# A change to a kernel

A Trainium2 kernel in raw Bass. Each change is traced through the code before it is run; then its result is given, and at the end why.

## The inputs

From the reference program:

~~~python
D_MODEL = 1024
BATCH = 1
SEQ = 2048
DEPTH = 1
F32 = jnp.float32
EPS = 1e-6
N_MEM = 256
D_MIX = D_MODEL
D_A = D_MIX // 4
D_B = D_MIX // 4
D_C = D_MIX // 4
D_D = D_MIX - D_A - D_B - D_C
HG_HEADS = 4
HG_DK = D_A // HG_HEADS
HG_DV = D_A // HG_HEADS
HG_CHUNK = 64
LRU_BLOCKS = 4
LRU_BW = D_B // LRU_BLOCKS
LRU_CONV = 4
LRU_C = 8.0
S5_GROUP = 16
S5_GROUPS = D_C // S5_GROUP
S5_STATE = 64
RW_HEADS = 4
RW_HD = D_D // RW_HEADS
RW_DECAY_LORA = 32
RW_A_LORA = 32
RW_G_LORA = 64
RW_LN_EPS = 64e-5
P_D = 3 * D_D + RW_DECAY_LORA + RW_A_LORA + RW_G_LORA
XA_HEADS = 4
XA_HD = D_MODEL // XA_HEADS
D_FF = 2816
FFN_CONV = 3
IN_SIZES = (D_A, D_A, D_A, D_A, D_B, D_B, D_C, P_D)
P_IN = sum(IN_SIZES)
IN_SPLITS = tuple(int(v) for v in np.cumsum(IN_SIZES)[:-1])
RW_SPLITS = tuple(int(v) for v in np.cumsum((D_D, D_D, D_D, RW_DECAY_LORA, RW_A_LORA, RW_G_LORA))[:-1])
kernel_name = 'hymba_style_hgrn2_rglru_s5_rwkv7_hybrid'
~~~

The reference program's inputs, by name, type and shape:

~~~text
x: float32 [1, 2048, 1024]
mem: float32 [1, 256, 1024]
lb_param: float32 [1, 256]
mix_norm: float32 [1, 1024]
w_in: float32 [1, 1024, 2688]
w_out: float32 [1, 1024, 1024]
hg_norm: float32 [1, 256]
lru_conv_w: float32 [1, 4, 256]
lru_conv_b: float32 [1, 256]
lru_wa: float32 [1, 4, 64, 64]
lru_ba: float32 [1, 4, 64]
lru_wx: float32 [1, 4, 64, 64]
lru_bx: float32 [1, 4, 64]
lru_lam: float32 [1, 4, 64]
lru_norm: float32 [1, 256]
s5_a_re: float32 [1, 16, 64]
s5_a_im: float32 [1, 16, 64]
s5_log_dt: float32 [1, 16]
s5_b_re: float32 [1, 16, 64, 16]
s5_b_im: float32 [1, 16, 64, 16]
s5_c_re: float32 [1, 16, 16, 64]
s5_c_im: float32 [1, 16, 16, 64]
s5_d: float32 [1, 256]
s5_w_glu: float32 [1, 256, 256]
s5_b_glu: float32 [1, 256]
s5_norm: float32 [1, 256]
rw_mu: float32 [1, 896]
rw_w0: float32 [1, 256]
rw_w_up: float32 [1, 32, 256]
rw_a0: float32 [1, 256]
rw_a_up: float32 [1, 32, 256]
rw_g_up: float32 [1, 64, 256]
rw_k_k: float32 [1, 256]
rw_k_a: float32 [1, 256]
rw_r_k: float32 [1, 4, 64]
rw_ln_g: float32 [1, 256]
rw_ln_b: float32 [1, 256]
xa_norm: float32 [1, 1024]
xa_mem_norm: float32 [1, 1024]
xa_wq: float32 [1, 1024, 1024]
xa_wkv: float32 [1, 1024, 2048]
xa_wo: float32 [1, 1024, 1024]
ffn_norm: float32 [1, 1024]
ffn_w_up: float32 [1, 1024, 5632]
ffn_conv_w: float32 [1, 3, 5632]
ffn_conv_b: float32 [1, 5632]
ffn_w_down: float32 [1, 2816, 1024]
final_norm: float32 [1024]
~~~

## The kernel

This version passes the check below. Parts that the changes do not touch are left out, as marked.

~~~python
from contextlib import ExitStack
import concourse.bass as bass
import numpy as np
from concourse import mybir
F32 = mybir.dt.float32
F32R = mybir.dt.float32r
I32 = mybir.dt.int32
ALU = mybir.AluOpType
ACT = mybir.ActivationFunctionType
AX_X = mybir.AxisListType.X
P = 128
SEQ, D_MODEL, N_MEM = 2048, 1024, 256
# ... lines 13 to 37 left out
    def __init__(self, sem, n=1, unit=1, seed=0):
        self.sem, self.n, self.unit, self.seed = sem, n, unit, seed
    def at(self, p, k=None, back=0):
        k = self.n if k is None else k + 1
        return self.sem, p * (self.n * self.unit) + ((self.seed - back) * self.n + k) * self.unit
    def seed_by(self, engine):
        engine.sem_inc(self.sem, self.seed * self.n * self.unit)
class Own:
    def __init__(self, engine, sem, p=0, n=0):
        self.engine, self.sem, self.p, self.n, self.k = engine, sem, p, n, 0
    def done(self, instruction, signal=None, k=0):
        if signal is None:
            instruction.then_inc(self.sem, 1)
            self.k += 1
            self.engine.wait_ge(self.sem, self.p * self.n + self.k)
        else:
            instruction.then_inc(signal.sem, 1)
            self.engine.wait_ge(*signal.at(self.p, k))
    def check(self):
        assert self.k == self.n, f"{self.k} instructions of its own in a pass, {self.n} were said"
def load_constants(nc, ctx, mixers, D):
    def sb(name, shape, dt=F32):
        return ctx.enter_context(nc.sbuf_tensor(name, shape, dt))
# ... lines 61 to 69 left out
    C = {"prm": prm, "ident": cst[:, 0:P], "headones": cst[:, P:2 * P], "ones": cst[:, 2 * P:3 * P], "reset": cst[:, 3 * P:],
         "pair_mask": masks[:, 0:2 * P].rearrange("p (m n) -> p m n", m=2),
         "level_mask": masks[:, 2 * P:].rearrange("p (m n) -> p m n", n=HD),
         "lora": lora, "lru_w": lru_w, "loaded": sem("constants_loaded"), "loaded_n": 5 * 16,
         "prepared": sem("constants_prepared")}
# ... lines 75 to 84 left out
    own_a, own_v = sem("prep_act_own"), sem("prep_dve_own")
    with nc.Block() as block:
        @block.sync
        def _(sp):
            for dst, src in ((prm[:], D["prm"]), (cst[:], D["cst"]), (masks[:], D["masks"]), (lora[:], D["lora"]),
                             (lru_w[:], D["lru_w"])):
                sp.dma_start(dst, src).then_inc(C["loaded"], 16)
        @block.scalar
        def _(act):
            own = Own(act, own_a)
            act.wait_ge(C["loaded"], C["loaded_n"])
            own.done(act.activation(d[5], cols("lru_lam", G2), ACT.Abs))
            own.done(act.activation(d[5], d[5], ACT.Exp, scale=-1.0))
            own.done(act.activation(d[5], d[5], ACT.Ln, bias=1.0))
        @block.vector
        def _(dve):
            own = Own(dve, own_v)
            dve.wait_ge(C["loaded"], C["loaded_n"])
            own.done(dve.memset(d[7], 0.0))
            own.done(dve.tensor_scalar(d[6], cols("lru_lam", G2), -1.0, 0.0, ALU.mult, ALU.max))
            dve.wait_ge(own_a, 3)
            own.done(dve.tensor_tensor(d[6], d[6], d[5], ALU.add))
            own.done(dve.tensor_scalar(d[0], d[6], -LRU_C, None, ALU.mult))
            own.done(dve.tensor_scalar(d[1], d[6], LRU_C, None, ALU.mult))
            own.done(dve.tensor_tensor(d[3], cols("lb_param", G2), cols("lb_param", G2), ALU.subtract))
            own.done(dve.tensor_scalar(d[3], d[3], 0.0, None, ALU.max))
            own.done(dve.tensor_scalar(d[2], d[3], -1.0, 1.0, ALU.mult, ALU.add))
            own.done(dve.tensor_scalar(d[4], cols("rw_k_a", G2), -1.0, 1.0, ALU.mult, ALU.add))
            dve.memset(d[7], 0.0).then_inc(C["prepared"], 1)
    return C
def project_and_prepare(nc, ctx, D, C):
    with ExitStack() as mem:
        def sb(name, shape, dt=F32):
            return mem.enter_context(nc.sbuf_tensor(name, shape, dt))
        def bank(name, shape):
            return mem.enter_context(nc.psum_tensor(name, shape, F32))
        def sig(name, n=1, unit=1, seed=0):
            return Signal(nc.alloc_semaphore(name), n, unit, seed)
# ... lines 123 to 170 left out
        block = mem.enter_context(nc.Block())
# ... lines 172 to 229 left out
        def _(pool):
            def run(p, has_next):
                for n in range(NF):
                    pool.wait_ge(*w_high_ready.at(p, n))
                    pool.tensor_tensor(w_low[:, n % WR], w_ring[:, n % WR], w_high[:, n % WR], ALU.subtract).then_inc(w_split.sem, 1)
            blocks(nc.gpsimd.Fori, run)
# ... lines 236 to 310 left out
        def _(act):
# ... lines 312 to 328 left out
            def run(p, has_next):
# ... lines 330 to 386 left out
                for t in range(G2):
                    last = act.activation(T["ag"][:, t], T["ag"][:, t], ACT.Ln, bias=1.0, scale=C["lb"][:, t:t + 1])
# ... lines 389 to 421 left out
        def _(dve):
# ... lines 423 to 432 left out
            def scale_block(p):
# ... lines 434 to 436 left out
                for j in range(CB):
                    last = dve.tensor_scalar(x_t[:, j], x_t[:, j], rstd[:, j:j + 1], None, ALU.mult)
# ... lines 439 to 446 left out
            def run(p, has_next):
# ... lines 448 to 457 left out
                for t in range(G2):
                    dve.wait_ge(*proj_out.at(p, 7 + t))
                    xc = T["xc"][:, t]
                    last = LRU_TAPS - 1
# ... lines 462 to 531 left out
                own.done(dve.tensor_scalar(T["inv"][:, 0], aux_v[:], 1.0 / (G2 * P), EPS, ALU.mult, ALU.add), vaux_out, 6)
                dve.wait_ge(*b_root.at(p))
                own.done(dve.reciprocal(T["inv"][:, 0], T["inv"][:, 0]))
# ... lines 535 to 538 left out
            mean_square(0)
# ... lines 540 to 546 stand in the diff
        def bank(name, shape):
            return mem.enter_context(nc.psum_tensor(name, shape, F32))
        def sig(name, n=1, unit=1, seed=0):
            return Signal(nc.alloc_semaphore(name), n, unit, seed)
# ... lines 551 to 595 left out
        loaded = [sig(f"loaded{u}", 2, 16) for u in range(2)]
# ... lines 597 to 610 left out
        rhs_done, rhs_ready, sa_done, sa_ready, ds_done = (sig(n) for n in (
# ... lines 612 to 618 stand in the diff
            return slice(q * HD, (q + 1) * HD)
        def slot(q, t):
            return q * G2 + t
        def head(q, t):
            return slice((t * 2 + q) * HD, (t * 2 + q + 1) * HD)
        def heads(mask, n):
            return mask.broadcast_to([P, H, n])
# ... lines 626 to 630 left out
        def _(sp):
            for s in stored:
                s.seed_by(sp)
            def load(p, u):
                at = bass.ds(p, 1)
                for dst, src in ((feats[u][:], D["scan"][at, :, 0:len(SCAN) - 1]), (cs[u][:, :, 1:], D["scan"][at, :, len(SCAN) - 1])):
                    names = " ".join("bcd"[:len(src.shape) - 2])
                    sp.dma_start(dst, src.rearrange(f"a p {names} -> (a p) {names}")).then_inc(loaded[u].sem, 16)
            def load_v(p, u):
                at = bass.ds(p, 1)
                for dst, src in ((va[u][:], D["va"][at]), (vd[u][:], D["vd"][at])):
                    sp.dma_start(dst, src.rearrange("a p b -> (a p) b")).then_inc(v_loaded[u].sem, 16)
            def run(i, k, u, steps, has_b):
# ... lines 644 to 648 left out
                    load(i + 3, 1 - u)
# ... lines 650 to 657 stand in the diff
        @block.gpsimd
        def _(pool):
# ... lines 660 to 663 left out
            def prepare(p, k, u):
                pool.wait_ge(*loaded[u].at(k))
                q, kk, cum = feats[u][:, Q], feats[u][:, K], feats[u][:, CUM]
                for part in PARTS:
                    for m in part:
# ... lines 669 to 672 left out
                        last = pool.tensor_tensor(x1, c1, middle, ALU.subtract)
                    last.then_inc(exponents.sem, 1)
                for n, part in enumerate(PARTS):
                    pool.wait_ge(*exp_a.at(p, n))
                    for m in part:
# ... lines 678 to 680 left out
                        last = pool.tensor_tensor(x1, x1, q1, ALU.mult)
                last.then_inc(halves_ready.sem, 1)
# ... lines 683 to 692 left out
                    prepare(i + 2, k + 1, u)
# ... lines 694 to 699 stand in the diff
            for s in (cx_out, tok_out, oy_out, diag_out):
                s.seed_by(act)
            def prepare_d(p, u):
                act.wait_ge(*mids.at(p))
                s = small[u]
                for t in range(G2):
                    act.activation(e_from[u][:, t], cs[u][:, t], ACT.Exp, bias=s[:, 0, t:t + 1], scale=DECAY)
                    act.activation(e_to[u][:, t], cs[u][:, t, 1:], ACT.Exp, bias=s[:, 1, t:t + 1], scale=-DECAY)
                act.activation(s[:, 3], s[:, 1], ACT.Exp)
                act.activation(s[:, 4], s[:, 2], ACT.Exp, scale=DECAY).then_inc(exp_d.sem, 1)
            def prepare_a(p, u):
# ... lines 711 to 714 left out
                act.activation(small[u][:, 5], cum[:, :, TC - 1], ACT.Exp).then_inc(exp_qk.sem, 1)
            def exp_halves(p, u, n):
                act.wait_ge(*exponents.at(p, n))
                at = slice(0, 3) if n == 0 else slice(3, NL)
                act.activation(halves[u][:, at], halves[u][:, at], ACT.Exp).then_inc(exp_a.sem, 1)
# ... lines 720 to 724 left out
            def run(i, k, u, steps, has_b):
                n, v = i + 1, 1 - u
                has_a, has_prep = steps > 0, steps > 1
# ... lines 728 to 731 left out
                if has_b:
                    act.wait_ge(*rhs_done.at(i))
                    act.activation(rhs[:].rearrange("p (q t) n -> p q (t n)", q=2), ps_t[:, :, 2 * G2 * HD:3 * G2 * HD], ACT.Copy,
                                   scale=-1.0).then_inc(rhs_ready.sem, 1)
# ... lines 736 to 738 left out
                for level in range(NI - 1):
# ... lines 740 to 743 left out
                    if level == 0 and has_b:
                        act.wait_ge(*scored_a.at(i, 1))
                        for j in range(2):
                            last = act.activation(scores_a[u][rows(j), :, rows(j)], diag_a[rows(j)], ACT.Copy)
# ... lines 748 to 754 left out
                    if level == 2 and has_prep:
                        act.wait_ge(*loaded[u].at(k + 1))
# ... lines 757 to 760 left out
                if has_a:
# ... lines 762 to 764 left out
                    for j in range(2):
                        last = act.activation(inv[v][rows(j), :, rows(j)].rearrange("p (g t) n -> p g t n", g=2),
                                              ps_g[rows(j), :, 2 * P:3 * P].rearrange("p g (t n) -> p g t n", t=G2), ACT.Copy)
                    last.then_inc(inv_out.sem, 1)
# ... lines 769 to 772 left out
                    act.activation(kc_tok[v][:].rearrange("p t n -> p (t n)"), ps_k[:, 1, 0:G2 * TC], ACT.Copy).then_inc(tok_out.sem, 1)
# ... lines 774 to 779 stand in the diff
            exp_halves(0, 0, 1)
# ... lines 781 to 784 left out
        def _(dve):
            start = Own(dve, own["start"])
            dve.wait_ge(C["prepared"], 1)
            zeros = [x[u][:] for u in range(2) for x in (state_a, state_d, scores_a, scores_d, inv)]
            for x in (*zeros, diag_a[:], cs[0][:, :, 0:1], cs[1][:, :, 0:1]):
                last = dve.memset(x, 0.0)
            start.done(last)
            dve.wait_ge(C["loaded"], C["loaded_n"])
# ... lines 793 to 795 left out
            def prepare_mid(p, k, u):
                dve.wait_ge(*loaded[u].at(k))
# ... lines 798 to 844 left out
            def run(i, k, u, steps, has_b):
                n, v = i + 1, 1 - u
                has_a, has_prep = steps > 0, steps > 1
                def multiply(level):
                    for g in range(2):
                        dve.wait_ge(*y_done.at(n, 2 * level + g))
                        dve.tensor_tensor(w[:, g], eye.broadcast_to([P, G2, HD]), ps_g[:, g, 0:P].rearrange("p (t n) -> p t n", t=G2),
                                          ALU.subtract).then_inc(w_ready.sem, 1)
# ... lines 853 to 868 left out
                if has_b and has_a:
                    state_steps(i, u)
                if has_a:
# ... lines 872 to 877 stand in the diff
                    if has_b:
                        dve.wait_ge(*out_done.at(i))
# ... lines 880 to 885 stand in the diff
                    start_inverse(n + 1)
                if has_a:
# ... lines 888 to 890 left out
                    hold(*scored_a.at(n, 0))
# ... lines 892 to 897 stand in the diff
            iterations(run)
        @block.tensor
        def _(pe):
            pe.wait_ge(C["loaded"], C["loaded_n"])
# ... lines 902 to 976 left out
            def right_sides(i, k, u):
# ... lines 978 to 982 left out
                for t in range(G2):
                    for q in range(2):
                        pe.matmul(to(q, t), scores_d[u][:, KPK, slot(q, t)], vd[u][:, head(q, t)], start=t == 0, stop=False,
                                  skip_group_check=True)
# ... lines 987 to 1028 left out
            def run(i, k, u, steps, has_b):
                n, v = i + 1, 1 - u
                has_a, has_prep = steps > 0, steps > 1
# ... lines 1032 to 1084 left out
                if has_prep:
                    first_kinds(n + 1, u)
# ... lines 1087 to 1125 stand in the diff
        gate = sb("gate", [P, G2, SEQ])
        y_sub = u_sub[:].rearrange("p h (t c) -> p h t c", t=L)
        sq = u_g[:].rearrange("p g n -> p (g n)").rearrange("p (t n) -> p t n", t=G2)
# ... lines 1129 to 1137 stand in the diff
        v_done, v_out = sig("v_done", NBANK), sig("v_out", NBANK)
        m_ready, l_done, l_out = sig("m_ready", STEPS), sig("l_done", STEPS * NBANK), sig("l_out", STEPS * NBANK)
        y_done, y_out = sig("y_done5", NBANK), sig("y_out5", NBANK)
        yt_done, yt_out = sig("yt_done", NBANK), sig("yt_out", NBANK)
        glu_done, glu_out = sig("glu_done", NBANK), sig("glu_out", NBANK)
# ... lines 1143 to 1158 stand in the diff
                    sp.dma_start(D["late"][b * CB:(b + 1) * CB, :, len(LATE) - 1, t].rearrange("c p n -> p c n"),
                                 yt[:, t, b * TB:(b + 1) * TB].rearrange("p (c n) -> p c n", c=CB)).then_inc(stored.sem, 16)
# ... lines 1161 to 1174 stand in the diff
            for n in range(4):
                act.wait_ge(*wt_done.at(0, n))
                act.activation(w_in[:, 4 * n:4 * n + 4].rearrange("p g n -> p (g n)"), ps[:, 4 + n], ACT.Copy).then_inc(wt_out.sem, 1)
            for n in range(NBANK):
                act.wait_ge(*v_done.at(0, n))
                act.activation(h[:, 2 * n:2 * n + 2, 1:], ps[:, n].rearrange("p (g n) -> p g n", g=2), ACT.Copy).then_inc(v_out.sem, 1)
            for n in range(NBANK):
                half, g = n // 4, n % 4 * 4
                act.wait_ge(*y_done.at(0, n))
                act.activation(y_sub[:, half, :, g * GC:(g + 4) * GC].rearrange("p t (g c) -> p g t c", g=4),
                               ps[:, n].rearrange("p (g t c) -> p g t c", g=4, t=L), ACT.Gelu_apprx_tanh).then_inc(y_out.sem, 1)
            for n in range(NBANK):
                t, b = n // NB, n % NB
                act.wait_ge(*glu_done.at(0, n))
                act.activation(gate[:, t, b * TB:(b + 1) * TB], ps[:, n], ACT.Sigmoid, bias=col("s5_b_glu", t)).then_inc(glu_out.sem, 1)
# ... lines 1190 to 1196 left out
        @block.vector
# ... lines 1198 to 1260 stand in the diff
                    o_re, o_im = (re[:, L], im[:, L]) if n == 1 else (mr[:, (n - 1) % 2], mi[:, (n - 1) % 2])
                    times(s_re, s_im, o_re, o_im, o_re, o_im)
                c = coef[:, n % 2]
                for half in range(2):
                    r = slice(half * NP, (half + 1) * NP)
                    dve.tensor_copy(c[r, :, half], s_re[r])
                    last = ts(c[r, :, 1 - half], s_im[r], sign[r, 1:2], None, MUL)
                me.done(last)
# ... lines 1269 to 1274 left out
            for n in range(4):
                dve.wait_ge(*t_done.at(0, n))
                for g in range(4 * n, 4 * n + 4):
                    last = stt(taps[:, g], ident, d_skip[:, g:g + 1], ps[:, n, g % 4 * P:(g % 4 + 1) * P], MUL, ADD)
                last.then_inc(t_out.sem, 1)
            for n in range(STEPS):
# ... lines 1281 to 1283 left out
                for m in range(NBANK):
                    dve.wait_ge(*l_done.at(0, n * NBANK + m))
                    to = h[:, 2 * m:2 * m + 2, 1 + d:]
                    tt(to, to, ps[:, m].rearrange("p (g n) -> p g n", g=2)[:, :, 0:NS - d], ADD).then_inc(l_out.sem, 1)
            for n in range(NBANK):
                half, t, j = n // 4, n // 2 % 2, n % 2 * 4
                dve.wait_ge(*yt_done.at(0, n))
                to = yt[:, t].rearrange("p (h s l) -> p h l s", h=2, l=L)[:, half, j:j + 4]
                dve.tensor_copy(to, ps[:, n].rearrange("p (l s) -> p l s", l=4)).then_inc(yt_out.sem, 1)
            for n in range(NBANK):
# ... lines 1294 to 1297 left out
                tt(yt[:, t, at], yt[:, t, at], gate[:, t, at], MUL).then_inc(o_ready.sem, 1)
            for b in range(NB):
                at = slice(b * TB, (b + 1) * TB)
                dve.wait_ge(*n_done.at(0, b))
                ts(inv[:, at], ps[:, b], 1.0 / (G2 * P), EPS, MUL, ADD).then_inc(n_out.sem, 1)
            for b in range(NB):
                at = slice(b * TB, (b + 1) * TB)
                dve.wait_ge(*n_root.at(0, b))
                me.done(dve.reciprocal(inv[:, at], inv[:, at]))
                dve.wait_ge(*sq_ready.at(0, G2 * b + 1))
# ... lines 1308 to 1343 stand in the diff
                    mm = pe.transpose(ps[:, 4 + n, g % 4 * P:(g % 4 + 1) * P], w_p[:, g].rearrange("p s c -> p (s c)"), ident)
# ... lines 1345 to 1362 left out
            for n in range(NBANK):
                half, g0 = n // 4, n % 4 * 4
# ... lines 1365 to 1371 left out
            for n in range(NBANK):
                half, t, j = n // 4, n // 2 % 2, n % 2 * 4
                pe.wait_ge(*y_out.at(0, max(n, 4 * half + 3)))
                for k in range(4):
                    mm = pe.transpose(ps[:, n, k * P:(k + 1) * P], y_sub[:, half, j + k, t * P:(t + 1) * P], ident)
                mm.then_inc(yt_done.sem, 1)
# ... lines 1378 to 1383 stand in the diff
            for b in range(NB):
                pe.wait_ge(*glu_out.at(0, b))
                pe.wait_ge(*sq_ready.at(0, G2 * b + 1))
                for k in range(G2):
                    mm = pe.matmul(ps[:, b], ones, sq[:, k, b * TB:(b + 1) * TB], start=k == 0, stop=k == G2 - 1)
                mm.then_inc(n_done.sem, 1)
PASSES = ((0, 0), (0, 1), (1, 0))
def mix_out(nc, ctx, D, C):
    with ExitStack() as mem:
        def sb(name, shape, dt=F32):
            return mem.enter_context(nc.sbuf_tensor(name, shape, dt))
        def sig(name, n=1, unit=1, seed=0):
            return Signal(nc.alloc_semaphore(name), n, unit, seed)
# ... lines 1397 to 1413 left out
        loaded = [sig(f"m_loaded{u}", 3, 16) for u in range(2)]
# ... lines 1415 to 1417 left out
        S = {n: sig("m_" + n, 1, 1, seed) for n, seed in names.items()}
        h1_stored = sig("h1_stored", 1, 16)
        own_fin, own_pool, sp_hold = (sig("m_own_" + n).sem for n in ("fin", "pool", "hold"))
        block = mem.enter_context(nc.Block())
# ... lines 1422 to 1432 left out
        def _(sp):
# ... lines 1434 to 1468 left out
        def _(pe):
# ... lines 1470 to 1499 left out
        def _(pool):
            def finish(p, u):
                pool.wait_ge(*S["rstd"].at(p))
                o = whole[u][:, 0:G2]
                Own(pool, own_pool, p, 1).done(pool.tensor_tensor(o, oy[u][:, 0], head_var[:, 0], ALU.mult))
                pool.tensor_tensor(o, o, late[u][:, AG], ALU.mult).then_inc(S["o_mixed"].sem, 1)
            def parts(p, i, u, has_before, has_next, has_after):
                if has_next:
                    finish(p + 1, 1 - u)
            tiles(nc.gpsimd.Fori, parts, lambda: finish(0, 0))
        @block.scalar
        def _(act):
# ... lines 1512 to 1597 left out
def attend_memory(nc, ctx, D, C):
    with ExitStack() as mem:
        def sb(name, shape, dt=F32):
            return mem.enter_context(nc.sbuf_tensor(name, shape, dt))
        def sig(name, n=1, unit=1, seed=0):
            return Signal(nc.alloc_semaphore(name), n, unit, seed)
        MT = N_MEM // P
        KVT = 2 * KT
# ... lines 1606 to 1610 left out
        with ExitStack() as pre:
            def psb(name, shape):
                return pre.enter_context(nc.sbuf_tensor(name, shape, F32))
# ... lines 1614 to 1638 left out
                def _(sp):
                    sp.dma_start(m_t[:], D["mem"].rearrange("(j p) n -> p j n", p=P)).then_inc(m_in.sem, 16)
                    for n in range(NT):
                        if n >= NW:
                            sp.wait_ge(*multiplied(n - NW))
                        if n < KVT:
                            src = D["wkv"][n]
                        elif n < KVT + KT:
                            src = D["wq_t"][n - KVT]
                        else:
                            src = D["wo"][n - KVT - KT]
                        sp.dma_start(ring[:, n % NW], src).then_inc(w_in[n % NW].sem, 16)
                @block.scalar
                def _(act):
                    me = Own(act, own_a)
                    act.wait_ge(*m_in.at(0))
                    for j in range(MT):
                        me.done(act.activation(m_junk[:], m_t[:, j], ACT.Square, accum_out=m_sq[:, j:j + 1]),
                                *((m_sumsq,) if j == MT - 1 else ()))
                    act.wait_ge(*m_ms.at(0))
                    me.done(act.activation(m_sq[:], m_sq[:], ACT.Sqrt), m_root)
                    for n in range(KVT):
                        act.wait_ge(*kv_done.at(0, n))
                        act.activation(kv[:, n], ps[:, n % 4, 0:N_MEM], ACT.Copy).then_inc(kv_out.sem, 1)
                    for n in range(4 * XA_HEADS):
                        act.wait_ge(*vw_done.at(0, n))
                        h, j, half = n // 4, n // 2 % 2, n % 2
                        act.activation(val_w[0][:, h * MT + j, half * D_HALF:(half + 1) * D_HALF], ps[:, 4 + n % 4],
                                       ACT.Copy).then_inc(vw_high.sem, 1)
                @block.vector
                def _(dve):
                    me = Own(dve, own_v)
                    dve.wait_ge(*m_sumsq.at(0))
                    me.done(dve.tensor_scalar(m_sq[:], m_sq[:], 1.0 / D_MODEL, EPS, ALU.mult, ALU.add), m_ms)
                    dve.wait_ge(*m_root.at(0))
                    me.done(dve.reciprocal(m_sq[:], m_sq[:]))
                    for j in range(MT):
                        last = dve.tensor_scalar(m_t[:, j], m_t[:, j], m_sq[:, j:j + 1], None, ALU.mult)
                    last.then_inc(m_scaled.sem, 1)
                    for k in range(KT):
                        dve.wait_ge(*m_turned.at(0, k))
                        dve.tensor_scalar(mn[:, k], ps[:, k, 0:N_MEM], col("xa_mem_norm", k), None, ALU.mult)\
                           .then_inc(mn_ready.sem, 1)
                    for n in range(4 * XA_HEADS):
                        dve.wait_ge(*kw_done.at(0, n))
                        h, k = n // 4, n % 4 * 2
                        src, (high, low) = (ps[:, n % 4].rearrange("p (k m) -> p k m", k=2),
                                            (x[:, k:k + 2, h * N_MEM:(h + 1) * N_MEM] for x in key_w))
                        me.done(dve.tensor_copy(high, src))
                        dve.tensor_tensor(low, src, high, ALU.subtract).then_inc(kw_out.sem, 1)
                    for n in range(4 * XA_HEADS):
                        dve.wait_ge(*vw_high.at(0, n))
                        h, j, half = n // 4, n // 2 % 2, n % 2
                        high, low = (x[:, h * MT + j, half * D_HALF:(half + 1) * D_HALF] for x in val_w)
                        dve.tensor_tensor(low, ps[:, 4 + n % 4], high, ALU.subtract).then_inc(vw_out.sem, 1)
# ... lines 1694 to 1750 left out
        ps_h = mem.enter_context(nc.psum_tensor("ps_h", [P, 2, TB], F32))
        ps_m = mem.enter_context(nc.psum_tensor("ps_turned", [P, 2, TB], F32))
        SCALE = XA_HD ** -0.5
# ... lines 1754 to 1757 left out
        S = {n: sig("s3_" + n) for n in names}
        h2_stored, h3_stored = sig("h2_stored", 1, 16), sig("h3_stored", 1, 16, 1)
        own_hn_high = sig("s3_own_hn_high").sem
        own = {n: sig("s3_own_" + n).sem for n in ("dve_soft", "dve_n1", "dve_n2", "dve_hn", "sp_hold")}
        block = mem.enter_context(nc.Block())
# ... lines 1763 to 1818 left out
            def times(ps, lhs, rhs, outs, p, done):
                pe.wait_ge(*S[outs + "0"].at(p))
                for half in range(2):
                    for k in range(KT):
                        if half == 0 and k == KT // 2:
                            pe.wait_ge(*S[outs + "1"].at(p))
                        for a, b in PASSES:
                            mm = pe.matmul(ps[:, half], lhs[a][:, k], rhs[b][:, k, half * TB:(half + 1) * TB],
                                           start=k == a == b == 0, stop=k == KT - 1 and a == 1)
                mm.then_inc(S[done].sem, 1)
# ... lines 1829 to 1956 left out
def gated_mlp(nc, ctx, D, C):
    with ExitStack() as mem:
        def sb(name, shape, dt=F32):
            return mem.enter_context(nc.sbuf_tensor(name, shape, dt))
        def sig(name, n=1, unit=1, seed=0):
            return Signal(nc.alloc_semaphore(name), n, unit, seed)
        DH = D_MODEL // 2
        PAIRS, UNROLL = FF_T // 2, 4
        UP, DOWN, ITEMS = 0, FF_T, 2 * FF_T + 2
        BEFORE_LAST = FF_T - 2
        HN = DOWN + BEFORE_LAST
# ... lines 1968 to 1972 left out
        raw = sb("ffn_raw", [P, 2, 2, 2 + TB])
        tails = sb("tails", [P, FF_T, 2, 2])
        gate, value = sb("ffn_gate", [P, TB]), sb("ffn_value", [P, TB])
# ... lines 1976 to 1980 left out
        ps = mem.enter_context(nc.psum_tensor("ffn_ps", [P, 8, TB], F32))
        loaded = [sig(f"ring_in{u}", ITEMS // 2, 16, 1) for u in range(2)]
# ... lines 1983 to 1993 left out
        block = mem.enter_context(nc.Block())
# ... lines 1995 to 2135 left out
        def _(dve):
# ... lines 2137 to 2148 left out
            def low_hn(p, item):
                for u in range(2):
                    dst, high_part = (x[:, u * KT // 2:(u + 1) * KT // 2].rearrange("p k n -> p (k n)") for x in (hn[1], hn[0]))
                    low(p, item + u, dst, high_part, u)
            def taps(u, g, f, dst, own, signal=None):
                src, at = raw[:, u, g], C["col_at"]
                own.done(dve.tensor_scalar(dst, src[:, 2:2 + TB], at("ffn_conv_w2", f), at("ffn_conv_b", f), ALU.mult, ALU.add))
                own.done(dve.scalar_tensor_tensor(dst, src[:, 1:1 + TB], at("ffn_conv_w1", f), dst, ALU.mult, ALU.add))
                last = dve.scalar_tensor_tensor(dst, src[:, 0:TB], at("ffn_conv_w0", f), dst, ALU.mult, ALU.add)
# ... lines 2158 to 2228 left out
    at, n = {}, 0
    for name, a in parts.items():
        at[name] = n
# ... lines 2232 to 2243 left out
def lay_out(i):
# ... lines 2245 to 2267 left out
    a["s5_d"] = np.tile(i["s5_d"][0].reshape(16, 16).T, (8, 1))
    half = np.arange(P)[:, None] < HD
# ... lines 2270 to 2280 left out
    a["final_gain"] = np.broadcast_to(i["final_norm"], (P, D_MODEL))
    return {n: np.ascontiguousarray(v) for n, v in a.items()}, at
SCRATCH = {"scan": (NCH, P, len(SCAN), G2, TC), "late": (NCH, P, len(LATE), G2, TC), "va": (NCH, P, G2 * P), "cu": (NCH, P, G2 * P),
           "vd": (NCH, P, G2 * P), "oy": (NCH, P, 2, G2, TC), "h1": (SEQ, D_MODEL), "h2": (SEQ, D_MODEL), "h3t": (KT, P, SEQ)}
def build(nc, D):
# ... lines 2286 to 2294 stand in the diff
def kernel(**inputs):
    import concourse.bacc as bacc
    from concourse.bass_utils import run_bass_kernel_spmd
    arrays, prm_at = lay_out({name: np.asarray(a) for name, a in inputs.items()})
    nc = bacc.Bacc("TRN2", target_bir_lowering=False, num_devices=1)
    D = {n: nc.dram_tensor("in_" + n, a.shape, F32, kind="ExternalInput").ap() for n, a in arrays.items()}
    D["prm_at"] = prm_at
    for n, shape in SCRATCH.items():
        D[n] = nc.dram_tensor("scratch_" + n, shape, F32, kind="Internal").ap()
    D["out"] = nc.dram_tensor("out", (SEQ, D_MODEL), F32, kind="ExternalOutput").ap()
# ... lines 2305 to 2307 left out
~~~

## The check

Each version is built for the chip and then run in the instruction-level simulator with its race detector on. The run must end, and the outputs must be finite and agree with the reference within bounds. A version can fail by a data race, a semaphore race, a deadlock, NaN or inf, wrong values, a read of memory that it has not written, or a refusal by the build. The simulator fills memory that was never written with NaN and refuses most reads of bytes that still belong to an earlier tile. The race detector takes semaphore waits and drains, with what follows from them, as order. Queue order serves between TensorE's matmuls and transposes, except in the row-tile case below; on another engine it does not order a compute instruction's write after an earlier compute instruction's read, whatever the distance. It also counts as data races, when nothing orders them, two engines on one PSUM bank and 32-partition quadrant, reads included; two matmuls from different row tiles of one tiling mode into one bank and quadrant; and two Pool instructions in which different Q7 cores both read or both write the same 16 partitions, the cores being counted from each operand's start partition. A wait on an engine's compute instruction covers its earlier compute instructions. Most reads of SBUF or PSUM bytes last written under another tensor's name are refused, padding included.

## Change 1, to the kernel above

~~~diff
--- before.py
+++ after.py
@@ -540,7 +540,91 @@
             scale_block(0)
             gained(0)
             blocks(nc.vector.Fori, run)
-def scan_chunks(nc, ctx, D, C):
+S5_GROUPS, S5_STATE, S5_WIDTH = 16, 64, 16
+S5_BLOCK = P // S5_WIDTH
+def s5_buffers(nc, ctx):
+    def sb(name, shape):
+        return ctx.enter_context(nc.sbuf_tensor(name, shape, F32))
+    NG, GC, L = S5_GROUPS, S5_WIDTH, S5_BLOCK
+    S = {n: sb("s5_" + n, shape) for n, shape in (
+        ("raw", [P, 3, NG]), ("sign", [P, 2]), ("b_in", [P, 2, NG, GC]), ("c_in", [P, 2, NG, GC]), ("d_skip", [P, NG]),
+        ("re", [P, L + 1, NG]), ("im", [P, L + 1, NG]), ("sre", [P, L + 1, NG]), ("sim", [P, L + 1, NG]), ("simb", [P, L + 1, NG]),
+        ("b_bar", [P, 2, NG, GC]), ("b_pad", [P, NG, 3, GC]), ("c_pad", [P, NG, 2 * L, GC]), ("w_p", [P, NG, L, GC]),
+        ("tmp", [P, NG, GC]), ("u_sub", [P, 2, L * NG * GC]), ("u_grouped", [P, 2, L * NG * GC]))}
+    S["v"] = [sb(f"s5_v{n}", [P, NG]) for n in range(8)]
+    return S
+def s5_times(dve, me, S5, out_re, out_im, x_re, x_im, y_re, y_im):
+    v = S5["v"]
+    dve.tensor_tensor(v[5][:], x_im, y_im, ALU.mult)
+    dve.tensor_tensor(v[6][:], x_im, y_re, ALU.mult)
+    dve.tensor_tensor(v[7][:], x_re, y_im, ALU.mult)
+    me.done(dve.tensor_tensor(v[4][:], x_re, y_re, ALU.mult))
+    dve.tensor_tensor(out_re, v[4][:], v[5][:], ALU.subtract)
+    me.done(dve.tensor_tensor(out_im, v[6][:], v[7][:], ALU.add))
+def s5_first_powers(dve, me, S5, loaded, dt_done, decay_arg, angle, sines):
+    v, raw, re, im, L = S5["v"], S5["raw"], S5["re"], S5["im"], S5_BLOCK
+    ts, stt, tt = dve.tensor_scalar, dve.scalar_tensor_tensor, dve.tensor_tensor
+    for x in (S5["b_pad"][:], S5["c_pad"][:, :, 0:L - 1], re[:, 0], im[:, 0]):
+        last = dve.memset(x, 0.0)
+    me.done(last)
+    me.done(dve.memset(re[:, 0], 1.0))
+    dve.wait_ge(*loaded.at(0, 1))
+    lr, li = raw[:, 0], raw[:, 1]
+    dve.wait_ge(*dt_done.at(0))
+    me.done(tt(v[1][:], lr, v[0][:], ALU.mult), decay_arg)
+    me.done(tt(v[2][:], li, v[0][:], ALU.mult))
+    me.done(ts(v[5][:], v[2][:], float(1 / (2 * np.pi)), 12582912.0, ALU.mult, ALU.add))
+    me.done(ts(v[5][:], v[5][:], -12582912.0, None, ALU.add))
+    me.done(stt(v[2][:], v[5][:], -6.28125, v[2][:], ALU.mult, ALU.add))
+    me.done(stt(v[2][:], v[5][:], -float(2 * np.pi - 6.28125), v[2][:], ALU.mult, ALU.add))
+    me.done(ts(v[2][:], v[2][:], 3.1415925, -3.1415925, ALU.min, ALU.max), angle)
+    dve.wait_ge(*sines.at(0))
+    me.done(tt(v[4][:], v[4][:], v[4][:], ALU.mult))
+    me.done(ts(v[4][:], v[4][:], -2.0, 1.0, ALU.mult, ALU.add))
+    me.done(tt(re[:, 1], v[4][:], v[1][:], ALU.mult))
+    me.done(tt(im[:, 1], v[3][:], v[1][:], ALU.mult))
+def s5_power(dve, me, S5, n):
+    re, im = S5["re"], S5["im"]
+    s5_times(dve, me, S5, re[:, n + 1], im[:, n + 1], re[:, n], im[:, n], re[:, 1], im[:, 1])
+def s5_gain(dve, me, S5):
+    v, re, im = S5["v"], S5["re"], S5["im"]
+    lr, li = S5["raw"][:, 0], S5["raw"][:, 1]
+    ts, tt = dve.tensor_scalar, dve.tensor_tensor
+    me.done(ts(v[0][:], re[:, 1], -1.0, None, ALU.add))
+    tt(v[1][:], lr, lr, ALU.mult)
+    me.done(tt(v[2][:], li, li, ALU.mult))
+    me.done(tt(v[1][:], v[1][:], v[2][:], ALU.add))
+    me.done(dve.reciprocal(v[1][:], v[1][:]))
+    me.done(ts(v[3][:], li, -1.0, None, ALU.mult))
+    s5_times(dve, me, S5, v[2][:], v[0][:], v[0][:], im[:, 1], lr, v[3][:])
+    me.done(tt(v[2][:], v[2][:], v[1][:], ALU.mult))
+    me.done(tt(v[0][:], v[0][:], v[1][:], ALU.mult))
+    me.done(ts(v[0][:], v[0][:], S5["sign"][:, 0:1], None, ALU.mult))
+def s5_signs(dve, me, S5):
+    ts, sign = dve.tensor_scalar, S5["sign"]
+    ts(S5["sre"][:], S5["re"][:], sign[:, 1:2], None, ALU.mult)
+    ts(S5["simb"][:], S5["im"][:], sign[:, 0:1], None, ALU.mult)
+    me.done(ts(S5["sim"][:], S5["im"][:], -1.0, None, ALU.mult))
+def s5_wide(x):
+    return x.rearrange("p (g c) -> p g c", c=1).broadcast_to([P, S5_GROUPS, S5_WIDTH])
+def s5_input(dve, me, S5, n):
+    tt, v, tmp, b_in, b_bar = dve.tensor_tensor, S5["v"], S5["tmp"], S5["b_in"], S5["b_bar"]
+    me.done(tt(tmp[:], b_in[:, 1 - n], s5_wide(v[0][:]), ALU.mult))
+    me.done(tt(b_bar[:, n], b_in[:, n], s5_wide(v[2][:]), ALU.mult))
+    me.done(tt(b_bar[:, n], b_bar[:, n], tmp[:], ALU.subtract if n else ALU.add))
+    if n == 0:
+        me.done(dve.tensor_copy(S5["b_pad"][:, :, 1], b_bar[:, 0]))
+def s5_output_row(dve, me, S5, n):
+    tt, tmp, c_in, row = dve.tensor_tensor, S5["tmp"], S5["c_in"], S5["c_pad"][:, :, S5_BLOCK - 1 + n]
+    me.done(tt(tmp[:], c_in[:, 1], s5_wide(S5["sim"][:, n]), ALU.mult))
+    me.done(tt(row, c_in[:, 0], s5_wide(S5["sre"][:, n]), ALU.mult))
+    me.done(tt(row, row, tmp[:], ALU.add))
+def s5_input_row(dve, me, S5, n):
+    tt, tmp, b_bar, row = dve.tensor_tensor, S5["tmp"], S5["b_bar"], S5["w_p"][:, :, S5_BLOCK - 1 - n]
+    me.done(tt(tmp[:], b_bar[:, 1], s5_wide(S5["simb"][:, n]), ALU.mult))
+    me.done(tt(row, b_bar[:, 0], s5_wide(S5["re"][:, n]), ALU.mult))
+    me.done(tt(row, row, tmp[:], ALU.add))
+def scan_chunks(nc, ctx, D, C, S5):
     with ExitStack() as mem:
         def sb(name, shape, dt=F32):
             return mem.enter_context(nc.sbuf_tensor(name, shape, dt))
@@ -612,7 +696,9 @@
             "rhs_done", "rhs_ready", "sa_done", "sa_ready", "ds_done"))
         states, out_done, oy_out = sig("states", 1, 1, 2), sig("out_done", 1, 1, 2), sig("oy_out", 1, 1, 2)
         stored = [sig(f"oy_stored{u}", 1, 16, 1) for u in range(2)]
-        own = {n: sig("s2_own_" + n).sem for n in ("dve_a", "dve_b", "start")}
+        own = {n: sig("s2_own_" + n).sem for n in ("dve_a", "dve_b", "start", "s5", "s5_act")}
+        s5_loaded, s5_tables, u_in = sig("s5_loaded", 2, 16), sig("s5_tables", 3, 16), sig("u_in", 1, 16)
+        decay_arg, dt_done, angle, sines = sig("decay_arg"), sig("dt_done"), sig("angle"), sig("sines")
         block = mem.enter_context(nc.Block())
         LAST = NCH - 1
         def rows(q):
@@ -650,8 +736,14 @@
                 if has_b:
                     sp.wait_ge(*oy_out.at(i))
                     sp.dma_start(D["oy"][bass.ds(i, 1)].rearrange("a p k t n -> (a p) k t n"), oy[u][:]).then_inc(stored[u].sem, 16)
+            for name in ("raw", "sign"):
+                sp.dma_start(S5[name][:], D["s5_" + name]).then_inc(s5_loaded.sem, 16)
             for u in range(2):
                 load(u, u)
+            for name, src in (("b_in", "s5_b"), ("c_in", "s5_c"), ("d_skip", "s5_d")):
+                sp.dma_start(S5[name][:], D[src]).then_inc(s5_tables.sem, 16)
+            src = D["cu"].rearrange("c n x -> (c n x)").rearrange("(h s m) -> s h m", h=2, s=P)
+            sp.dma_start(S5["u_sub"][:], src).then_inc(u_in.sem, 16)
             iterations(run)
             for s in stored:
                 sp.wait_ge(*s.at(NCH // 2 - 1))
@@ -694,6 +786,10 @@
             pool.wait_ge(C["loaded"], C["loaded_n"])
             prepare(0, 0, 0)
             iterations(run)
+            pool.wait_ge(*u_in.at(0))
+            for half in range(2):
+                pool.tensor_copy(S5["u_grouped"][:, half].rearrange("p (g t c) -> p g t c", g=S5_GROUPS, t=S5_BLOCK),
+                                 S5["u_sub"][:, half].rearrange("p (t g c) -> p g t c", g=S5_GROUPS, t=S5_BLOCK))
         @block.scalar
         def _(act):
             act.wait_ge(C["prepared"], 1)
@@ -774,6 +870,14 @@
                     act.wait_ge(*cx_done.at(n))
                     act.activation(inv[v][0:HD, :, HD:].rearrange("p (g t) n -> p g t n", g=2),
                                    ps_g[0:HD, :, P:2 * P].rearrange("p g (t n) -> p g t n", t=G2), ACT.Copy, scale=-1.0).then_inc(cx_out.sem, 1)
+            me, v = Own(act, own["s5_act"]), S5["v"]
+            act.wait_ge(*s5_loaded.at(0, 1))
+            me.done(act.activation(v[0][:], S5["raw"][:, 2], ACT.Exp), dt_done)
+            act.wait_ge(*decay_arg.at(0))
+            me.done(act.activation(v[1][:], v[1][:], ACT.Exp))
+            act.wait_ge(*angle.at(0))
+            me.done(act.activation(v[3][:], v[2][:], ACT.Sin))
+            me.done(act.activation(v[4][:], v[2][:], ACT.Sin, scale=0.5), sines)
             act.wait_ge(*loaded[0].at(0))
             prepare_d(0, 0)
             exp_halves(0, 0, 0)
@@ -872,6 +976,15 @@
                     multiply(2)
                 if has_prep:
                     prepare_mid(i + 2, k + 1, u)
+                if i < 1:
+                    for n in (1, 2, 3) if i < 0 else (6, 7):
+                        s5_power(dve, s5, S5, n)
+                elif i == 1:
+                    dve.wait_ge(*s5_tables.at(0))
+                    s5_signs(dve, s5, S5)
+                    s5_input(dve, s5, S5, 0)
+                elif i < 2 + S5_BLOCK + 1:
+                    s5_output_row(dve, s5, S5, i - 2)
                 if has_a:
                     multiply(3)
                 if has_prep:
@@ -880,6 +993,16 @@
                     prepare_kr(i + 2, u)
                 if has_a:
                     multiply(4)
+                if i < 0:
+                    for n in (4, 5):
+                        s5_power(dve, s5, S5, n)
+                elif i == 0:
+                    s5_gain(dve, s5, S5)
+                elif i == 1:
+                    s5_input(dve, s5, S5, 1)
+                elif i < 2 + S5_BLOCK:
+                    s5_input_row(dve, s5, S5, i - 2)
+                if has_a:
                     dve.wait_ge(*cy_done.at(n))
                     dve.tensor_copy(corner_y[HD:].rearrange("p (g t) n -> p g (t n)", g=2), ps_g[HD:, :, 0:P]).then_inc(cy_out.sem, 1)
                 if has_prep:
@@ -892,6 +1015,8 @@
                     wait_own(me, pick(me, 3, 0))
                     wait_own(me, pick(me, 4, 1))
                     pick(me, 5, 2).then_inc(scored_a.sem, 1)
+            s5 = Own(dve, own["s5"])
+            s5_first_powers(dve, s5, S5, s5_loaded, dt_done, decay_arg, angle, sines)
             prepare_mid(0, 0, 0)
             prepare_kr(0, 0)
             start_inverse(0)
@@ -1087,39 +1212,26 @@
             triangles(0, 0)
             first_kinds(0, 0)
             iterations(run)
-def state_space(nc, ctx, D, C):
+def state_space(nc, ctx, D, C, S5):
     with ExitStack() as mem:
         def sb(name, shape, dt=F32):
             return mem.enter_context(nc.sbuf_tensor(name, shape, dt))
         def sig(name, n=1, unit=1, seed=0):
             return Signal(nc.alloc_semaphore(name), n, unit, seed)
-        NG, NP, GC = 16, 64, 16
-        L = P // GC
+        NG, NP, GC, L = S5_GROUPS, S5_STATE, S5_WIDTH, S5_BLOCK
         NS = SEQ // L
         HALF = NS // 2
         STEPS = NS.bit_length() - 1
         NBANK = 8
-        raw = sb("s5_raw", [P, 3, NG])
-        b_in, c_in = sb("b_in", [P, 2, NG, GC]), sb("c_in", [P, 2, NG, GC])
-        d_skip = sb("d_skip", [P, NG])
-        sign = sb("sign", [P, 2])
+        d_skip, sign, v, re, im, b_pad, w_p, c_pad, u_sub = (S5[n] for n in (
+            "d_skip", "sign", "v", "re", "im", "b_pad", "w_p", "c_pad", "u_sub"))
         corner = sb("corner", [P, P])
         w_glu = sb("w_glu", [P, G2, G2, P])
-        v = [sb(f"s5_v{n}", [P, NG]) for n in range(8)]
-        re, im = sb("pow_re", [P, L + 1, NG]), sb("pow_im", [P, L + 1, NG])
-        sre, sim = sb("sgn_re", [P, L + 1, NG]), sb("sgn_im", [P, L + 1, NG])
-        simb = sb("sgn_imb", [P, L + 1, NG])
         mr, mi = sb("step_re", [P, 2, NG]), sb("step_im", [P, 2, NG])
         coef = sb("coef", [P, 2, NG, 2])
-        b_bar = sb("b_bar", [P, 2, NG, GC])
-        b_pad = sb("b_pad", [P, NG, 2 * L - 1, GC])
-        w_p = sb("w_p", [P, NG, L, GC])
-        c_pad = sb("c_pad", [P, NG, 2 * L, GC])
-        tmp = sb("s5_tmp", [P, NG, GC])
         w_in = sb("s5_w_in", [P, NG, P])
         taps = sb("taps", [P, NG, P])
         step = [sb(f"step{u}", [P, NG, P]) for u in range(2)]
-        u_sub = sb("u_sub", [P, 2, L * NG * GC])
         u_g = sb("u_g", [P, NG, NS])
         h = sb("s5_h", [P, NG, 1 + NS])
         yt = sb("yt", [P, G2, SEQ])
@@ -1129,9 +1241,7 @@
         inv = sb("s5_inv", [P, SEQ])
         ps = mem.enter_context(nc.psum_tensor("s5_ps", [P, NBANK, TB], F32))
         ident, ones, col = C["ident"], C["ones"], C["col"]
-        loaded, u_in = sig("s5_loaded", 7, 16), sig("u_in", 1, 16)
-        decay_arg, dt_done, root_arg, powers1 = sig("decay_arg"), sig("dt_done"), sig("angle"), sig("sines")
-        weights, c_ready = sig("s5_weights"), sig("c_ready")
+        loaded = sig("s5_late_loaded", 2, 16)
         u_turned, u_out = sig("u_turned", NBANK), sig("u_out", NBANK)
         t_done, t_out = sig("taps_done", 4), sig("taps_out", 4)
         wt_done, wt_out = sig("wt_done", 4), sig("wt_out", 4)
@@ -1143,16 +1253,12 @@
         o_ready, sq_ready = sig("o_ready", NBANK), sig("sq_ready", NBANK)
         n_done, n_out, n_root, yc_ready = sig("n_done", NB), sig("n_out", NB), sig("n_root", NB), sig("yc_ready", NB)
         stored = sig("yc_stored", NB * G2, 16)
-        u_grouped = sig("u_grouped")
-        own_v, own_a = sig("s5_dve_own").sem, sig("s5_act_own").sem
+        own_v = sig("s5_dve_own").sem
         block = mem.enter_context(nc.Block())
         @block.sync
         def _(sp):
-            for dst, src in ((raw, "s5_raw"), (b_in, "s5_b"), (c_in, "s5_c"), (d_skip, "s5_d"), (sign, "s5_sign"),
-                             (corner, "s5_corner"), (w_glu, "s5_glu")):
+            for dst, src in ((corner, "s5_corner"), (w_glu, "s5_glu")):
                 sp.dma_start(dst[:], D[src]).then_inc(loaded.sem, 16)
-            src = D["cu"].rearrange("c n x -> (c n x)").rearrange("(h s m) -> s h m", h=2, s=HALF)
-            sp.dma_start(u_sub[:], src).then_inc(u_in.sem, 16)
             for b in range(NB):
                 sp.wait_ge(*yc_ready.at(0, b))
                 for t in range(G2):
@@ -1161,14 +1267,6 @@
             sp.wait_ge(*stored.at(0))
         @block.scalar
         def _(act):
-            me = Own(act, own_a)
-            act.wait_ge(*loaded.at(0))
-            me.done(act.activation(v[0][:], raw[:, 2], ACT.Exp), dt_done)
-            act.wait_ge(*decay_arg.at(0))
-            me.done(act.activation(v[1][:], v[1][:], ACT.Exp))
-            act.wait_ge(*root_arg.at(0))
-            me.done(act.activation(v[3][:], v[2][:], ACT.Sin))
-            me.done(act.activation(v[4][:], v[2][:], ACT.Sin, scale=0.5), powers1)
             for n in range(NBANK):
                 act.wait_ge(*u_turned.at(0, n))
                 act.activation(u_g[:, 2 * n:2 * n + 2].rearrange("p g n -> p (g n)"), ps[:, n], ACT.Copy).then_inc(u_out.sem, 1)
@@ -1198,63 +1296,11 @@
         def _(dve):
             me = Own(dve, own_v)
             tt, ts, stt = dve.tensor_tensor, dve.tensor_scalar, dve.scalar_tensor_tensor
-            ADD, SUB, MUL = ALU.add, ALU.subtract, ALU.mult
-            for x in (b_pad[:], c_pad[:], h[:, :, 0:1], re[:, 0], im[:, 0]):
-                last = dve.memset(x, 0.0)
-            me.done(last)
-            me.done(dve.memset(re[:, 0], 1.0))
-            dve.wait_ge(*loaded.at(0))
-            lr, li = raw[:, 0], raw[:, 1]
-            dve.wait_ge(*dt_done.at(0))
-            me.done(tt(v[1][:], lr, v[0][:], MUL), decay_arg)
-            me.done(tt(v[2][:], li, v[0][:], MUL))
-            me.done(ts(v[5][:], v[2][:], float(1 / (2 * np.pi)), 12582912.0, MUL, ADD))
-            me.done(ts(v[5][:], v[5][:], -12582912.0, None, ADD))
-            me.done(stt(v[2][:], v[5][:], -6.28125, v[2][:], MUL, ADD))
-            me.done(stt(v[2][:], v[5][:], -float(2 * np.pi - 6.28125), v[2][:], MUL, ADD))
-            me.done(ts(v[2][:], v[2][:], 3.1415925, -3.1415925, ALU.min, ALU.max), root_arg)
-            dve.wait_ge(*powers1.at(0))
-            me.done(tt(v[4][:], v[4][:], v[4][:], MUL))
-            me.done(ts(v[4][:], v[4][:], -2.0, 1.0, MUL, ADD))
-            me.done(tt(re[:, 1], v[4][:], v[1][:], MUL))
-            me.done(tt(im[:, 1], v[3][:], v[1][:], MUL))
-            def times(out_re, out_im, x_re, x_im, y_re, y_im):
-                tt(v[5][:], x_im, y_im, MUL)
-                tt(v[6][:], x_im, y_re, MUL)
-                tt(v[7][:], x_re, y_im, MUL)
-                me.done(tt(v[4][:], x_re, y_re, MUL))
-                tt(out_re, v[4][:], v[5][:], SUB)
-                me.done(tt(out_im, v[6][:], v[7][:], ADD))
-            for n in range(1, L):
-                times(re[:, n + 1], im[:, n + 1], re[:, n], im[:, n], re[:, 1], im[:, 1])
-            me.done(ts(v[0][:], re[:, 1], -1.0, None, ADD))
-            tt(v[1][:], lr, lr, MUL)
-            me.done(tt(v[2][:], li, li, MUL))
-            me.done(tt(v[1][:], v[1][:], v[2][:], ADD))
-            me.done(dve.reciprocal(v[1][:], v[1][:]))
-            me.done(ts(v[3][:], li, -1.0, None, MUL))
-            times(v[2][:], v[0][:], v[0][:], im[:, 1], lr, v[3][:])
-            me.done(tt(v[2][:], v[2][:], v[1][:], MUL))
-            me.done(tt(v[0][:], v[0][:], v[1][:], MUL))
-            me.done(ts(v[0][:], v[0][:], sign[:, 0:1], None, MUL))
-            ts(sre[:], re[:], sign[:, 1:2], None, MUL)
-            ts(simb[:], im[:], sign[:, 0:1], None, MUL)
-            me.done(ts(sim[:], im[:], -1.0, None, MUL))
-            def wide(x):
-                return x.rearrange("p (g c) -> p g c", c=1).broadcast_to([P, NG, GC])
-            for n in range(2):
-                me.done(tt(tmp[:], b_in[:, 1 - n], wide(v[0][:]), MUL))
-                me.done(tt(b_bar[:, n], b_in[:, n], wide(v[2][:]), MUL))
-                me.done(tt(b_bar[:, n], b_bar[:, n], tmp[:], SUB if n else ADD))
-            me.done(dve.tensor_copy(b_pad[:, :, L - 1], b_bar[:, 0]))
-            for n in range(L + 1):
-                me.done(tt(tmp[:], c_in[:, 1], wide(sim[:, n]), MUL))
-                me.done(tt(c_pad[:, :, L - 1 + n], c_in[:, 0], wide(sre[:, n]), MUL))
-                me.done(tt(c_pad[:, :, L - 1 + n], c_pad[:, :, L - 1 + n], tmp[:], ADD), *((c_ready,) if n == L else ()))
-            for n in range(L):
-                me.done(tt(tmp[:], b_bar[:, 1], wide(simb[:, n]), MUL))
-                me.done(tt(w_p[:, :, L - 1 - n], b_bar[:, 0], wide(re[:, n]), MUL))
-                me.done(tt(w_p[:, :, L - 1 - n], w_p[:, :, L - 1 - n], tmp[:], ADD), *((weights,) if n == L - 1 else ()))
+            ADD, MUL = ALU.add, ALU.mult
+            dve.memset(h[:, :, 0:1], 0.0)
+            dve.wait_ge(*loaded.at(0, 0))
+            def times(*args):
+                s5_times(dve, me, S5, *args)
             def make_step(n):
                 s_re, s_im = (re[:, L], im[:, L]) if n == 0 else (mr[:, n % 2], mi[:, n % 2])
                 if n:
@@ -1308,36 +1354,26 @@
                 for t in range(G2):
                     last = stt(yt[:, t, at], yt[:, t, at], col("s5_norm", t), inv[:, at], MUL, MUL)
                 last.then_inc(yc_ready.sem, 1)
-        @block.gpsimd
-        def _(pool):
-            pool.wait_ge(*u_in.at(0))
-            for half in range(2):
-                last = pool.tensor_copy(gate[:, half].rearrange("p (g t c) -> p g t c", g=NG, t=L),
-                                        u_sub[:, half].rearrange("p (t g c) -> p g t c", g=NG, t=L))
-            last.then_inc(u_grouped.sem, 1)
         @block.tensor
         def _(pe):
             pe.wait_ge(C["loaded"], C["loaded_n"])
-            pe.wait_ge(*u_grouped.at(0))
-            u4 = gate[:].rearrange("p h (g m) -> p h g m", g=NG)
+            u4 = S5["u_grouped"][:].rearrange("p h (g m) -> p h g m", g=NG)
             for n in range(NBANK):
                 for g in (2 * n, 2 * n + 1):
                     for half in range(2):
                         at = (g % 2 * 2 + half) * P
                         mm = pe.transpose(ps[:, n, at:at + P], u4[:, half, g], ident)
                 mm.then_inc(u_turned.sem, 1)
-            pe.wait_ge(*loaded.at(0))
-            pe.wait_ge(*c_ready.at(0))
             for n in range(4):
                 pe.wait_ge(*u_out.at(0, n))
                 for g in range(4 * n, 4 * n + 4):
                     for s in range(L):
-                        mm = pe.matmul(ps[:, n, g % 4 * P:(g % 4 + 1) * P],
-                                       b_pad[:, g, L - 1 - s:2 * L - 1 - s].rearrange("p s c -> p (s c)"),
+                        strip = slice(s // 2 * 2 * GC, (s // 2 + 1) * 2 * GC)
+                        mm = pe.matmul(ps[strip, n, g % 4 * P:(g % 4 + 1) * P],
+                                       b_pad[:, g, 1 - s % 2:3 - s % 2].rearrange("p s c -> p (s c)"),
                                        c_pad[:, g, L - 1 - s:2 * L - 1 - s].rearrange("p s c -> p (s c)"),
-                                       start=s == 0, stop=s == L - 1)
+                                       start=s % 2 == 0, stop=s % 2 == 1, skip_group_check=True)
                 mm.then_inc(t_done.sem, 1)
-            pe.wait_ge(*weights.at(0))
             for n in range(4):
                 pe.wait_ge(*u_out.at(0, 4 + n))
                 for g in range(4 * n, 4 * n + 4):
@@ -1378,6 +1414,7 @@
             for n in range(NBANK):
                 t, b = n // NB, n % NB
                 pe.wait_ge(*yt_out.at(0))
+                pe.wait_ge(*loaded.at(0))
                 for k in range(G2):
                     mm = pe.matmul(ps[:, n], w_glu[:, k, t], yt[:, k, b * TB:(b + 1) * TB], start=k == 0, stop=k == G2 - 1)
                 mm.then_inc(glu_done.sem, 1)
@@ -2286,9 +2323,13 @@
     with ExitStack() as ctx:
         with ExitStack() as mixers:
             C = load_constants(nc, ctx, mixers, D)
-            for stage in (project_and_prepare, scan_chunks, state_space):
-                with nc.cleanup_on_exit():
-                    stage(nc, ctx, D, C)
+            with nc.cleanup_on_exit():
+                project_and_prepare(nc, ctx, D, C)
+            with ExitStack() as s5:
+                S5 = s5_buffers(nc, s5)
+                for stage in (scan_chunks, state_space):
+                    with nc.cleanup_on_exit():
+                        stage(nc, ctx, D, C, S5)
         for stage in (mix_out, attend_memory, gated_mlp):
             with nc.cleanup_on_exit():
                 stage(nc, ctx, D, C)
~~~

### Trace

1. Hunks in order.
- New module helpers, plus `s5_buffers`: raw, sign, b_in, c_in, d_skip, powers, b_bar, `b_pad` [P,16,3,16], c_pad, w_p, tmp, u_sub, u_grouped, eight v.
- `scan_chunks` signals: own `s5`, `s5_act`; `s5_loaded` (2×16), `s5_tables` (3×16), `u_in` (16), and decay_arg, dt_done, angle, sines.
- SP: six more DMAs before `iterations`.
- Pool: two copies u_sub to u_grouped after `iterations`.
- ACT: Exp, Exp, Sin, Sin before the scan.
- DVE: pieces of s5 work by `i`, and `s5_first_powers` at the start.
- `state_space`: buffers taken from S5; `loaded` is now 2×16 for corner and w_glu; the coefficient code, the Pool block and the waits u_grouped, c_ready, weights go.
- DVE waits on `loaded.at(0, 0)`; PE waits on `loaded.at(0)` before GLU.
- Taps matmuls go to 32-partition strips.
- `build`: S5 spans two stages.

2. Is `i` a Python integer in `if i < 1`? `blocks` and `tiles` are handed an engine's `Fori`, while `iterations(run)` is handed none, so unrolled Python iterations are the natural reading; its body is left out. The `cu` size gives NCH: NCH·128·256 = 2048·256, so NCH = 16. The run starts at i = -1, as `has_b` and `n = i + 1` suggest.

3. Do all pieces run?
- i=-1: powers n=1,2,3, then 4,5, giving indices 2 to 6.
- i=0: n=6,7 give indices 7,8; then `s5_gain`.
- i=1: tables wait, signs, input 0, then input 1.
- i=2..10: output rows 0..8, c_pad rows 7..15.
- i=5, a middle trip: output row 3 and input row 3, w_p row 4.
- i=2..9: input rows 0..7, w_p rows 7..0.

c_pad rows 0..6 come from the memset. b_pad is zeroed and its middle row is copied from b_bar at i=1. The sequence is complete before i=15.

4. Are these DVE steps ordered? `s5_times` issues three products and waits on the fourth through `me.done`, which covers the earlier ones. The subtract is then followed by a waited add, so the next call may overwrite v[5] to v[7]. In `s5_gain`, `out_im` is v[0], which is also an input, but its readers are finished by then. `tmp` is reused only after the waited combining instruction. `s5_signs` ends with a waited `sim`, which covers sre and simb. Both zero memsets of re[:,0] and im[:,0] are waited before re[:,0] becomes 1. No unordered pair appears here.

5. ACT and DVE handshake: ACT waits for 32 on `s5_loaded`, the full sum of both DMAs, writes v[0] and raises dt_done to 1. DVE writes v[1] and raises decay_arg. ACT exponentiates v[1] and waits for it. DVE computes v[2] and raises angle. ACT writes v[3] and v[4] and raises sines. DVE reads v[1], v[3], v[4] afterwards. Neither side waits for something behind its own wait. The tables wait is 3×16 = 48, all three DMAs, and nothing in SP holds them back.

6. Pool: u_in reaches 16 from a single DMA. Both copies start at partition 0, so core k keeps the same partitions. Neither copy raises a signal. The transposes that read u_grouped lie in the next stage, beyond the Block exit and `cleanup_on_exit`. The next stage's unconditioned `corner` DMA may also reuse freed scan memory, so the boundary has to order completed work. Its code is not printed. All the new DMAs are waited for by a consumer before the boundary.

7. The taps. Is the strip form the same product? For s=0 the strip is partitions 0..31 with b_pad blocks 1:3, that is (B,0), `start=True`. For s=1 the strip is the same with blocks 0:2, that is (0,B), `start=False`, and it adds. For s=7 the strip is 96..127 with blocks 0:2 and c_pad 0:8. M is 32 and N is 128, within a bank. A start clears bits only over this bank and quadrant (the Trainium skill, PSUM page). Finished groups at other columns keep their data and are not added to again. K is 128 throughout, so there is one row tile. The values match the old full-width sum.

8. Space. S5 bytes per partition: 192+8+2048+2048+64+2880+2048+3072+16384+8192+1024+16384+16384+512 = 71240. The late stage's own buffers: 512+2048+256+256+8192+8192+16384+16384+16448+16384+16384+8192 = 109632. The sum is 180872 before the constants, whose full size is not printed, and net growth there is 4096. The scan stage grows by the full 71240, and its buffers are left out, so no total can be formed.

9. The removed waits. `c_ready` and `weights` covered c_pad, b_pad and w_p, all now written in the earlier stage. PE's old full wait on `loaded` becomes the one before GLU, value 2×16 = 32, which covers w_glu.

10. The remaining wait is `dve.wait_ge(*loaded.at(0, 0))`. With n=2, unit=16, seed=0, k becomes 1 and the value is (0+1)·16 = 16. SP issues
`for dst, src in ((corner, "s5_corner"), (w_glu, "s5_glu")): ... .then_inc(loaded.sem, 16)`
with no wait between them. Can 16 be reached other than by corner alone? Each DMA posts its share as separate engine completions, and both are in flight on one semaphore. For example, 10 from corner and 6 from w_glu make 16 with corner unfinished. The Trainium skill's DMA page warns of just this: two DMAs in flight sharing a semaphore can satisfy an intermediate threshold early, and one queue does not make completion FIFO.

11. Could step 10 be harmless because both increments are later waited for in full? PE's wait for 32 is sound, but DVE's for 16 is passed earlier and independently. The printed code elsewhere waits for whole sums (C["loaded"] for 80, s5_loaded for 32, s5_tables for 48) or gives each ring slot its own semaphore (`w_in[n % NW]`). The line where DVE reads corner is left out, yet the wait itself can already be met by different increments.

12. Weighing. The scheduled coefficient work, the strips and the handshakes close. The unseen scan-stage space and the stage boundary remain small risks. The ambiguous threshold of 16 over two unordered DMAs is present on every schedule and should be reported as a semaphore race, ahead of any data race on corner that follows from it.

Verdict before the run: it fails with a semaphore race (chance of passing: 12 in 100).

### Result

The version deadlocked.

~~~text
DeadlockException: Deadlock detected!
simulate(): machine quiescent with 58 timeline(s) still parked — deadlock:
  core 0 I-3573: parked on SemWait { wait: SyncWait { sync_type: semaphore, id: 138, ant_name: Some("raw_used"), wait_mode: sem_ge_imm, wait_value: Some(2), wait_reg: None }, receive_overhead_ns: 0 }
  core 0 I-3759: parked on SemWait { wait: SyncWait { sync_type: semaphore, id: 117, ant_name: Some("low_out"), wait_mode: sem_ge_imm, wait_value: Some(2), wait_reg: None }, receive_overhead_ns: 8 }
  core 0 I-4380: parked on SemWait { wait: SyncWait { sync_type: semaphore, id: 127, ant_name: Some("x_done"), wait_mode: sem_ge_imm, wait_value: Some(7), wait_reg: None }, receive_overhead_ns: 8 }
  core 0 I-5399: parked on SemWait { wait: SyncWait { sync_type: semaphore, id: 125, ant_name: Some("y_done"), wait_mode: sem_ge_imm, wait_value: Some(37), wait_reg: None }, receive_overhead_ns: 7 }
[cut]
~~~

## Trying a fix

Of the four printed waits, `x_done` 7 and `y_done` 37 fit the first trip of `scan_chunks`, `i = -1`; the rest of the message is cut. In the DVE's `run`, `n, v = i + 1, 1 - u` gives `n = 0`, and the closure `multiply` reads `n` when called. The added `for n in (1, 2, 3) if i < 0 else (6, 7):` rebinds it to 3 before `multiply(3)`. With, likely, 10 counts a pass, `y_done.at(3, 6)` is 3 * 10 + 7 = 37, where pass 0 needs 7. The TensorEngine never reaches 37 without the DVE's `w_ready`, so the others stop too: likely ACT on `x_done` 7, with `raw_used` 2 and `low_out` 2 behind. `for n in (4, 5):` repeats the slip before `cy_done.at(n)` and `start_inverse(n + 1)`. Both loops need a name of their own; the schedule can stay.

~~~diff
--- before.py
+++ after.py
@@ -978,6 +978,6 @@
                     prepare_mid(i + 2, k + 1, u)
                 if i < 1:
-                    for n in (1, 2, 3) if i < 0 else (6, 7):
-                        s5_power(dve, s5, S5, n)
+                    for power in (1, 2, 3) if i < 0 else (6, 7):
+                        s5_power(dve, s5, S5, power)
                 elif i == 1:
                     dve.wait_ge(*s5_tables.at(0))
@@ -995,6 +995,6 @@
                     multiply(4)
                 if i < 0:
-                    for n in (4, 5):
-                        s5_power(dve, s5, S5, n)
+                    for power in (4, 5):
+                        s5_power(dve, s5, S5, power)
                 elif i == 0:
                     s5_gain(dve, s5, S5)
~~~

With `n` left at `i + 1`, `multiply(3)`, `multiply(4)`, `cy_done` and `start_inverse` ask for their own pass again, and the powers are still all formed. The patch adds no count and no space. What the deadlock may have hidden is the wait `loaded.at(0, 0)` for 16 on a semaphore that two unordered DMAs raise in `state_space`; a semaphore race there is the main risk, with the stage boundary behind it. Chance of passing: 42 in 100.

The patched version failed with a semaphore race.

~~~text
SemaphoreRace: DVE (I-11912) waits for semaphore $104 s5_late_loaded >= 16, which can be met by SP (I-11795) (incremented it to 16) and also by SP (I-11796) (incremented it to 32): on hardware the wait may pass after either.
~~~

### A second try, on top of the first

The first cause held: the deadlock over the rebound `n` is gone, and a second fault that it hid now shows, the one that step 10 of the trace named. In `state_space`, SP issues the DMAs of `corner` (I-11795) and `w_glu` (I-11796) back to back, each adding 16 to `s5_late_loaded`. The DVE waits `loaded.at(0, 0)`, which is 16. The increment of `w_glu` is ordered neither after that wait nor after the increment of `corner`, so shares of both may fill the 16 with `corner` unfinished. The change brought in this wait in place of a full one. A repair must wait for the full 32 or give `corner` its own semaphore. The full sum needs one line and no new semaphore; PE's later `loaded.at(0)` already has that form.

~~~diff
--- before.py
+++ after.py
@@ -1299,5 +1299,5 @@
             ADD, MUL = ALU.add, ALU.mult
             dve.memset(h[:, :, 0:1], 0.0)
-            dve.wait_ge(*loaded.at(0, 0))
+            dve.wait_ge(*loaded.at(0))
             def times(*args):
                 s5_times(dve, me, S5, *args)
~~~

`loaded.at(0)` is 2 * 16 = 32, reached only when both DMAs have landed, so no increment is left uncounted. Neither DMA waits for anything of the DVE, so no deadlock follows, and no count or space changes. The run already got through `scan_chunks`. What is left is the rest of `state_space`: the strip matmuls, the `memset` of `h` without a wait of its own, and reads of `S5` across the stage boundary; all look ordered in the printed lines. Chance of passing: 82 in 100.

The patched version passed the check.

The passing run confirms both renames and the full wait together; the patched version was not run on a chip. The patch cures both faults. It gives up the DVE's start on `corner` before `w_glu` has landed. "A repair must wait for the full 32 or give `corner` its own semaphore" is too narrow: SP could also wait for 16 before issuing `w_glu`. The first try guessed, as marked, at the 10 counts and the other engines' waits. The second try's "all look ordered in the printed lines" goes too far: the code of the stage boundary and the TensorEngine's reads of `h` are left out, so for those two the passing run is the evidence.

## Why change 1 failed

Python's scoping decides the deadlock: a nested function reads the enclosing variable when it is called. Before the change the powers were formed in `state_space`, by `for n in range(1, L)`, outside any function that used `n` as a pass, so `scan_chunks` kept its own.

On a semaphore that only DMAs raise, as here, an increment that a wait for at least a count did not count is safe only when ordered after the wait or after the counted increments. The old full wait on `loaded` left none uncounted.

A chip would hang on the first fault too: these are emitted semaphore waits that no increment can meet, a cause of hangs named by the Trainium skill's page on debugging hangs.

The trace in hindsight. Step 3 failed. It wrote "i=-1: powers n=1,2,3, then 4,5" and checked only which powers were produced, as if the loop variable were private. The diff prints the loop directly before `multiply(3)`, and the context prints both `n, v = i + 1, 1 - u` and the body of `multiply`. Step 12's claim that the scheduled work closes fell with it.

Steps 10 and 11 found the second fault, and the second run reported it as the semaphore race that they predicted. It was hidden at first because the deadlock came in the earlier stage. Step 12 ranked it first only because the deadlock was missed. The patched version waits for 32. The space sums of step 8 recount correctly.

To carry over. When Python loops are inserted into a function that emits a kernel, check each loop variable against names used later and by nested functions, and recompute the next wait value with the rebound name.
